# A change to a kernel

A Trainium2 kernel in Tile. Each change is traced through the code before it is run; then its result is given, and at the end why.

## The inputs

From the reference program:

~~~python
D_MODEL = 1024
BATCH = 1
SEQ = 512
DEPTH = 1
HEAD_DIM = 64
FOX_HEADS = 8
FOX_WIDTH = FOX_HEADS * HEAD_DIM
DIFF_HEADS = 4
DIFF_QK_WIDTH = DIFF_HEADS * 2 * HEAD_DIM
DIFF_V_DIM = 2 * HEAD_DIM
DIFF_V_WIDTH = DIFF_HEADS * DIFF_V_DIM
IN_WIDTH = 3 * FOX_WIDTH + FOX_HEADS + 2 * DIFF_QK_WIDTH + DIFF_V_WIDTH + 2 * D_MODEL
MEM_LEN = 256
CROSS_HEADS = 4
CROSS_WIDTH = CROSS_HEADS * HEAD_DIM
N_GROUPS = 4
EXPERTS_PER_GROUP = 8
N_EXPERTS = N_GROUPS * EXPERTS_PER_GROUP
TOP_K = 2
D_FF_EXPERT = 512
MOE_BLOCK = 256
Q_BLOCK = 128
ROPE_THETA = 10000.0
NORM_EPS = 1e-6
SUBLN_EPS = 1e-5
FGATE_BIAS_INIT = 3.0
kernel_name = 'hybrid_fox_diffattn_hmoe_block'
~~~

The reference program's inputs, by name, type and shape:

~~~text
x: float32 [1, 512, 1024]
mem: float32 [1, 256, 1024]
positions: int32 [1, 512]
g_mix: float32 [1, 1024]
w_in: float32 [1, 1024, 5128]
b_fgate: float32 [1, 8]
w_branch_a: float32 [1, 512, 1024]
w_branch_b: float32 [1, 512, 1024]
w_out: float32 [1, 1024, 1024]
lambda_q1: float32 [1, 64]
lambda_k1: float32 [1, 64]
lambda_q2: float32 [1, 64]
lambda_k2: float32 [1, 64]
g_diff_sub: float32 [1, 128]
g_cross: float32 [1, 1024]
g_mem: float32 [1, 1024]
w_cq: float32 [1, 1024, 256]
w_ckv: float32 [1, 1024, 512]
w_co: float32 [1, 256, 1024]
g_ffn: float32 [1, 1024]
w_group: float32 [1, 1024, 4]
b_group: float32 [1, 4]
w_expert: float32 [1, 1024, 32]
b_expert: float32 [1, 32]
w_exp_gate: float32 [1, 32, 1024, 512]
w_exp_up: float32 [1, 32, 1024, 512]
w_exp_down: float32 [1, 32, 512, 1024]
g_final: float32 [1024]
~~~

## The kernel

This version passes the check below. Parts that the changes do not touch are left out, as marked.

~~~python
import math
from contextlib import ExitStack
from fractions import Fraction
import concourse.bass as bass
import concourse.tile as tile
from concourse import mybir
from concourse.bass import ds
from concourse._compat import with_exitstack
F32 = mybir.dt.float32
F32R = mybir.dt.float32r
BF = mybir.dt.bfloat16
I32 = mybir.dt.int32
AF = mybir.ActivationFunctionType
OP = mybir.AluOpType
AX = mybir.AxisListType
P = 128
D = 1024
S = 512
NT = S // P
KD = D // P
MEM = 256
NE = 32
CAP = 64
QUAD = 4
NEG = -1.0e30
# ... lines 26 to 35 stand in the diff
def tile_hybrid_block(
    ctx: ExitStack,
    tc: tile.TileContext,
    x, mem, positions, g_mix, w_in, b_fgate, w_branch_a, w_branch_b, w_out,
    lambda_q1, lambda_k1, lambda_q2, lambda_k2, g_diff_sub, g_cross, g_mem,
    w_cq, w_ckv, w_co, g_ffn, w_group, b_group, w_expert, b_expert,
    w_exp_gate, w_exp_up, w_exp_down, g_final, inv_freq, out,
):
    nc = tc.nc
    V, A, PE, G = nc.vector, nc.scalar, nc.tensor, nc.gpsimd
    cp = ctx.enter_context(tc.tile_pool(name="cp", bufs=1))
    pgp = ctx.enter_context(tc.tile_pool(name="pgp", bufs=NPG))
    ps = ctx.enter_context(tc.tile_pool(name="ps", bufs=1, space=bass.MemoryType.PSUM))
    ctx.enter_context(tc.manual_schedule())
    wstack, cstack = ExitStack(), ExitStack()
    c2 = cstack.enter_context(tc.tile_pool(name="c2", bufs=1, side="right"))
    c1 = wstack.enter_context(tc.tile_pool(name="c1", bufs=1))
    wk = wstack.enter_context(tc.tile_pool(name="wk", bufs=2))
    def page(shape, dt, name):
        return pgp.tile(list(shape), dt, name=name, tag="pg")
    bufs = {"w": 7, "pt": 5, "xn": 3, "tiny": 32, "ld": NLD}
    def work(shape, dt, name, tag="w"):
        return wk.tile(list(shape), dt, name=name, tag=tag, bufs=bufs[tag])
    def half(shape, dt, name):
        return work(shape, dt, name, "pt")
    def big(name, shape=(P, D), dt=F32, tag="xn"):
        return work(shape, dt, name, tag)
    def tiny(shape, name, dt=F32):
        return work(shape, dt, name, "tiny")
    def bank(name, tag):
        return ps.tile([P, 512], F32, name=name, tag=tag, bufs={"a": 2, "s": 4, "y": 2}[tag])
# ... lines 67 to 70 left out
    X = [page([P, 2, D], F32, f"x{i}") for i in range(2)]
    def xt(t):
        return X[t // 2][:, t % 2]
    def gvec(src, name, tag="xn"):
        t = big(name, tag=tag)
        nc.sync.dma_start(t, bcast(src, D))
        return t
    A.preload_act_table_set("natural_log_exp_and_others")
    for j in range(2):
        nc.sync.dma_start(xt(0)[:, 512 * j:512 * j + 512], xv[:, 0, 512 * j:512 * j + 512])
    gb = gvec(g_mix, "gb_mix")
    class Stream:
        def __init__(self):
            self.spec, self.raw, self.hl = [], {}, {}
# ... lines 85 to 87 left out
            self.scale, self.new, self.land, self.ahead = {}, {}, {}, {}
        def add(self, src, k, n):
            self.spec.append((src, k, n))
            return len(self.spec) - 1
        def load(self, upto):
            while self.loaded < min(upto, 2 * len(self.spec), self.done + self.ahead.get(self.loaded // 2, NLD)):
# ... lines 94 to 104 left out
                if i in self.scale:
                    G.tensor_tensor(raw, raw, self.scale[i][:, sl, None].to_broadcast([P, k // 2, n]), op=OP.mult)
                self.loaded += 1
        def split(self, upto):
            while self.done < min(upto, 2 * len(self.spec)):
                i, j = divmod(self.done, 2)
                self.load(self.done + 1)
                _, k, n = self.spec[i]
                if j == 0:
                    self.hl[i] = [self.new.get((i, u), page)([P, k, n], F32R, f"w{u}{i}") for u in "hl"]
                hi, lo = self.hl[i]
                sl = slice(j * k // 2, (j + 1) * k // 2)
                split(hi[:, sl], lo[:, sl], self.raw[self.done], G if self.done in self.pool else V)
                self.done += 1
                self.load(self.done + 4)
        def use(self, i, j=0):
            self.split(2 * i + 1 + j)
            self.next = 2 * i + 3 + j
            if not self.lazy:
                self.more()
            return self.hl[i]
        def more(self):
            self.split(self.next)
    def split(hi, lo, src, E=V):
        A.activation(hi, src, AF.Copy)
        E.tensor_tensor(lo, src, hi.bitcast(F32), op=OP.subtract)
    W = Stream()
    def wcols(col):
        return W.add(wv[:, :, col:col + 256], KD, 256)
# ... lines 134 to 148 left out
    nc.sync.dma_start(xt(1), xv[:, 1])
    W.load(2)
    for t in range(2, NT):
        nc.sync.dma_start(xt(t), xv[:, t])
    jp = c1.tile([P, P], F32, name="jp")
    G.iota(jp, pattern=[[1, P]], base=0, channel_multiplier=-1, allow_small_or_imprecise_dtypes=True)
    identf = cp.tile([P, P], F32, name="identf")
    V.tensor_scalar(identf, jp, 0.0, None, op0=OP.is_equal)
    epsd = cp.tile([P, 1], F32, name="epsd")
# ... lines 158 to 162 left out
    lg_r = c1.tile([P, KD, 8], F32, name="lg_r")
    def small(src, shape, apl, name, dt=F32):
        t = c1.tile(shape, dt, name=name)
# ... lines 166 to 175 left out
    gcc = c1.tile([P, KD], F32, name="gcc")
    nc.gpsimd.dma_start(gcc, g_cross[0].rearrange("(k p) -> p k", p=P))
    gfc = cp.tile([P, KD], F32, name="gfc")
    nc.gpsimd.dma_start(gfc, g_ffn[0].rearrange("(k p) -> p k", p=P))
    gfn = cp.tile([P, KD], F32, name="gfn")
    nc.gpsimd.dma_start(gfn, g_final.rearrange("(k p) -> p k", p=P))
    wr = c2.tile([P, KD, 36], F32, name="wr")
# ... lines 183 to 189 left out
        G.tensor_scalar(v, ss, inv_n, eps, op0=OP.mult, op1=OP.add)
# ... lines 191 to 204 left out
        V.scalar_tensor_tensor(t, yf, v, yf, op0=OP.mult, op1=OP.mult)
        V.tensor_scalar(t, t, -0.5, 1.5, op0=OP.mult, op1=OP.add)
        y2 = tiny([P, 1], f"{name}_z")
        V.tensor_tensor(y2, yf, t, op=OP.mult)
        return y2
    def rms_stat(src, name, pool=False, halves=False):
        junk = work([P, D], BF, name + "_j")
# ... lines 212 to 221 left out
        A.activation(ln, ss, AF.Ln, scale=1.0 / D, bias=epsd)
        r0 = tiny([P, 1], name + "_r0")
        A.activation(r0, ln, AF.Exp, scale=-0.5)
        v = tiny([P, 1], name + "_v")
        if not pool:
            V.tensor_scalar(v, ss, 1.0 / D, 1e-6, op0=OP.mult, op1=OP.add)
            return newton(r0, v, name)
        G.tensor_scalar(v, ss, 1.0 / D, 1e-6, op0=OP.mult, op1=OP.add)
        t, y = tiny([P, 1], name + "_t"), tiny([P, 1], name + "_z")
        G.tensor_tensor(t, r0, v, op=OP.mult)
        G.tensor_tensor(t, t, r0, op=OP.mult)
        G.tensor_scalar(t, t, -0.5, 1.5, op0=OP.mult, op1=OP.add)
        G.tensor_tensor(y, r0, t, op=OP.mult)
        return y
    def rms(src, g, name, n=1, r=None):
        r = r or rms_stat(src, name, halves=n > 1)
        xn = big(name + "_n")
        for j in range(n):
            sl = slice(D // n * j, D // n * (j + 1))
# ... lines 241 to 245 left out
    def mm3(o, lh, ll, rh, rl, first, last):
        PE.matmul(o, lh, rh, start=first, stop=False)
        PE.matmul(o, lh, rl, start=False, stop=False)
        PE.matmul(o, ll, rh, start=False, stop=last)
    def gemm(o, nk, lh, ll, rh, rl, mid=None):
        for k in range(nk):
            if mid is not None and 2 * k == nk:
                mid()
            mm3(o, lh(k), ll(k), rh(k), rl(k), k == 0, k == nk - 1)
    HH = [page([P, 4, S], F32R, f"hh{q}") for q in range(2)]
    HL = [page([P, 4, S], F32R, f"hl{q}") for q in range(2)]
    def hk(H, k, sl=slice(0, S)):
        return H[k // 4][:, k % 4, sl]
    fv = page([P, NT, 512], F32, "fv")
    def nat_unit(chunk, t, dst, d0, name, nt=1, mid=None):
        wh, wl = W.use(chunk, t // 2)
        o = bank(f"{name}p{t}", "a")
        for i in range(nt):
            sl = slice((t + i) * P, (t + i + 1) * P)
            gemm(o[:, 256 * i:256 * i + 256], KD, lambda k: hk(HH, k, sl), lambda k: hk(HL, k, sl),
                 lambda k: wh[:, k, :], lambda k: wl[:, k, :], mid)
        return lambda: A.activation(dst[:, t:t + nt, d0:d0 + 256],
                                    o[:, 0:256 * nt].rearrange("p (t d) -> p t d", d=256), AF.Copy)
    def t_unit(chunk, j, evac, name):
        wh, wl = W.use(chunk, j)
        o = bank(f"{name}p{j}", "a")
        sl = slice(j * P, (j + 1) * P)
        gemm(o, KD, lambda k: wh[:, k, sl], lambda k: wl[:, k, sl], lambda k: hk(HH, k), lambda k: hk(HL, k))
        return lambda: evac(j, o)
    xn = [rms(xt(0), gb, "nx0", 2)]
    def h_trans(t):
        pts = []
        for q in range(2):
            pt = bank(f"tx{t}{q}", "s")
            t4(pt, xn[t][:, q * 512:(q + 1) * 512])
            pts.append(pt.rearrange("p (a b) -> p a b", b=P))
        return pts
    def h_split(t, pts):
        sl = slice(t * P, (t + 1) * P)
        for q in range(2):
            split(HH[q][:, :, sl], HL[q][:, :, sl], pts[q])
    def h_next(t):
        pts = h_trans(t)
        r = rms_stat(xt(t + 1), f"nx{t + 1}") if t + 1 < NT else None
        h_split(t, pts)
        if r is not None:
            xn.append(rms(xt(t + 1), gb, f"nx{t + 1}", r=r))
# ... lines 293 to 296 left out
    W.split(1)
    h_split(0, pts)
    xn.append(rms(xt(1), gb, "nx1"))
# ... lines 300 to 343 left out
    A.activation(lna, ea, AF.Ln, bias=1.0)
    logf = work([P, NT, 8], F32, "logf")
    V.scalar_tensor_tensor(logf, zf, 0.0, lna, op0=OP.min, op1=OP.subtract)
    trif = c1.tile([P, P], F32, name="trif")
    V.tensor_scalar(trif, jp, 0.0, None, op0=OP.is_ge)
    identb = c1.tile([P, P], BF, name="identb")
    V.tensor_scalar(identb, jp, 0.0, None, op0=OP.is_equal)
    maskb = c1.tile([P, P], BF, name="maskb")
    V.tensor_scalar(maskb, jp, 0.0, NEG, op0=OP.is_gt, op1=OP.mult)
    ltb = c2.tile([P, P], BF, name="ltb")
    V.tensor_scalar(ltb, jp, 0.0, None, op0=OP.is_ge)
    cT = big("cT", (64, S), F32R)
    jm = c1.tile([64, 8], F32, name="jm")
    G.iota(jm, pattern=[[-1, 8]], base=0, channel_multiplier=1, allow_small_or_imprecise_dtypes=True)
# ... lines 358 to 361 left out
    V.tensor_tensor(sel8, jm, jm2, op=OP.add)
# ... lines 363 to 387 left out
        G.tensor_scalar(gcc, gcc, 0.125, None, op0=OP.mult)
# ... lines 389 to 404 left out
        G.tensor_tensor(k, k, kh, op=OP.subtract)
# ... lines 406 to 413 left out
    def rotary_tables():
        hf = scratch(5)
        G.tensor_scalar(hf, rot["ang"], 0.5, None, op0=OP.mult)
        z2 = scratch(6)
        G.tensor_tensor(z2, hf, hf, op=OP.mult)
# ... lines 419 to 425 left out
        G.tensor_tensor(sp, sp, hf, op=OP.mult)
        cn = horner([(-1.0) ** i / math.factorial(2 * i) for i in range(8)], scratch(10))
        sn = scratch(7)
        G.tensor_tensor(sn, sp, cn, op=OP.mult)
        G.tensor_scalar(sn, sn, 2.0, None, op0=OP.mult)
        cs = scratch(8)
        G.tensor_tensor(cs, sp, sp, op=OP.mult)
# ... lines 433 to 456 left out
        V.scalar_tensor_tensor(lam, es[0], LAM0, es[1], op0=OP.add, op1=OP.subtract)
# ... lines 458 to 464 left out
    class Fox:
# ... lines 466 to 499 left out
        def combine(self):
            ri = tiny([P, 2], f"ri{self.pr}{self.b}")
            V.reciprocal(ri, self.ls)
            for i in range(2):
                p = self.p[i][:, 0:self.n]
                V.tensor_scalar(p, p, ri[:, i:i + 1], None, op0=OP.mult)
# ... lines 506 to 529 left out
    late = []
# ... lines 531 to 556 left out
    class Diff:
# ... lines 558 to 582 left out
        def combine(self):
            g, b, n = self.g, self.b, self.n
            ri = tiny([P, 4], f"dr{g}{b}")
            V.reciprocal(ri, self.ls)
            rl = tiny([P, 4], f"dm{g}{b}")
            V.tensor_scalar(rl, ri, lam, None, op0=OP.mult)
            for u in range(2):
                p1, p2 = self.p[2 * u], self.p[2 * u + 1]
                V.tensor_scalar(p2[:, 0:n], p2[:, 0:n], rl[:, 2 * u + 1:2 * u + 2], None, op0=OP.mult)
                V.scalar_tensor_tensor(p1[:, 0:n], p1[:, 0:n], ri[:, 2 * u:2 * u + 1], p2[:, 0:n],
                                       op0=OP.mult, op1=OP.subtract)
# ... lines 594 to 622 left out
        def scale(self):
# ... lines 624 to 659 left out
        sl = slice(t * P, (t + 1) * P)
# ... lines 661 to 673 left out
        sl = slice(j * P, (j + 1) * P)
# ... lines 675 to 685 left out
    for c in range(4):
        c_ga.append(wcols(3080 + 256 * c))
        if c % 2 == 1:
            c_wa.append(W.add(wbr[0][:, :, 256 * (c - 1):256 * (c + 1)], 4, 512))
    for c in range(4):
        c_gb.append(wcols(4104 + 256 * c))
        if c == 3:
            for i in range(2):
                c_kv[i] = W.add(ckv[:, :, 256 * i:256 * i + 256], KD, 256)
        if c % 2 == 1:
            c_wb.append(W.add(wbr[1][:, :, 256 * (c - 1):256 * (c + 1)], 4, 512))
    GT = {}
    def gate_unit(br_, c, j):
        key = (br_, c // 2)
        if key not in GT:
            GT[key] = page([P, 4, S], F32, f"g{br_}{c // 2}")
        d = GT[key][:, 2 * (c % 2) + j]
        return t_unit((c_ga, c_gb)[br_][c], j, lambda j, o: A.activation(d, o, AF.Tanh, scale=0.5), f"w{br_}{c}")
    MH, ML = {}, {}
    def branch_unit(br_, c, j):
# ... lines 706 to 708 left out
        sl = slice(j * P, (j + 1) * P)
        gemm(o, 4, lambda k: wh[:, k, sl], lambda k: wl[:, k, sl], lambda k: YH[:, k, :], lambda k: YL[:, k, :])
        def evac():
# ... lines 712 to 715 left out
            if not MH:
                for i in range(2):
                    MH[i] = page([P, KD, S // 2], F32R, f"mh{i}")
                    ML[i] = page([P, KD, S // 2], F32R, f"ml{i}")
            V.tensor_tensor(ga, ga, GT[0, c][:, j], op=OP.add)
            for i in range(2):
                sl = slice(i * S // 2, (i + 1) * S // 2)
                A.activation(MH[i][:, 4 * c + j], ga[:, sl], AF.Copy, scale=0.5)
                V.scalar_tensor_tensor(ML[i][:, 4 * c + j], ga[:, sl], 0.5, MH[i][:, 4 * c + j].bitcast(F32),
                                       op0=OP.mult, op1=OP.subtract)
# ... lines 726 to 728 left out
    def u_fv1():
        for t in range(0, NT, 2):
            units.append(lambda t=t: nat_unit(c_fv[1], t, fv, 256, "fv1", 2))
    def u_dv(c):
        for t in range(0, NT, 2):
            units.append(lambda t=t: nat_unit(c_dv[c], t, dv, 256 * c, f"dv{c}", 2))
    u_fv1()
    for w in range(2):
        for j in range(2):
            units.append(lambda w=w, j=j: fox_unit(1, w, j))
    for w in range(2):
        for j in range(2):
            units.append(lambda w=w, j=j: rope_unit(0, w, j))
    u_dv(0)
    for w in range(2):
        for j in range(2):
            units.append(lambda w=w, j=j: rope_unit(1, w, j))
    u_dv(1)
    for br_ in range(2):
        for c in range(4):
            for j in range(2):
                if (br_, c) == (1, 3):
                    units.append(lambda j=j: mem_trans(j))
                units.append(lambda br_=br_, c=c, j=j: gate_unit(br_, c, j))
            if (br_, c) == (0, 3):
                units.append(lambda: mem_load())
            if (br_, c) == (1, 0):
                units.append(lambda: mem_stat())
            if (br_, c) in ((1, 1), (1, 2)):
                units.append(lambda c=c: mem_norm(c - 1))
            if (br_, c) == (1, 3):
                for i in range(2):
                    for j in range(2):
                        units.append(lambda i=i, j=j: kv_unit(i, j))
            if c % 2 == 1:
                for j in range(4):
                    units.append(lambda br_=br_, c=c, j=j: branch_unit(br_, c // 2, j))
    wov = w_out[0].rearrange("(k p) n -> p k n", p=P)
    c_wo = [W.add(wov[:, :, 256 * c:256 * c + 256], KD, 256) for c in range(4)]
    c_cq = W.add(w_cq[0].rearrange("(k p) n -> p k n", p=P), KD, 256)
    W.scale[c_cq] = gcc
    c_co = W.add(w_co[0].rearrange("(k p) n -> p k n", p=P), 2, D)
# ... lines 771 to 774 left out
    def unit():
        ev = None
        while ev is None:
            ev = units.pop()()
        return ev
    prev = fin = done = rows = None
    W.lazy = True
    Fox(0, 0).prep()
    for n, it in enumerate(its):
        it.scores()
        it.soft()
        while late:
            late.pop(0)()
        fe = rows() if rows is not None else None
        ev = unit()
        if fe is not None:
            fe()
        fin2 = prev.av() if prev is not None else None
# ... lines 793 to 804 left out
        it.combine()
        if fin is not None and isinstance(done, Diff):
            done.scale()
        W.more()
        if isinstance(it, Diff):
            ev()
            while late:
                late.pop(0)()
            ev = unit()
            W.more()
# ... lines 815 to 824 left out
        if n == 15:
            YB["h"] = page([P, 4, S], F32R, "ybh")
            YB["l"] = page([P, 4, S], F32R, "ybl")
        done, prev, fin = prev, it, fin2
# ... lines 829 to 832 left out
    fin2 = prev.av()
# ... lines 834 to 837 left out
    prev.scale()
# ... lines 839 to 841 left out
    while units:
        unit()()
        if len(units) == 4:
            X = [page([P, 2, D], F32, f"xr{i}") for i in range(2)]
            for i in range(2):
                nc.sync.dma_start(X[i], xv[:, 2 * i:2 * i + 2])
        if len(units) < 4:
            W.split(2 * c_wo[1] + 2 - len(units))
    A.preload_act_table_set("natural_log_exp_and_others")
    wstack.close()
    pg2 = ctx.enter_context(tc.tile_pool(name="pg2", reuse_waits="tile", bufs=NPG2))
    gq = ctx.enter_context(tc.tile_pool(name="gq", reuse_waits="tile", bufs=1))
    wk = wstack.enter_context(tc.tile_pool(name="wk2", reuse_waits="tile", bufs=2))
    bufs = {"w": 1, "tiny": 32, "q": 2, "qt": 1, "y": 1, "hT": 2, "R": NT}
    def page2(shape, dt, name):
        return pg2.tile(list(shape), dt, name=name, tag="pg2")
    W.new[c_co, "h"] = page2
    def out_unit(t, c, *more):
        wh, wl = W.hl[c_wo[c]]
        o = {}
        for u in (t, *more):
            o[u] = bank(f"wop{c}{u}", "a")[:, 0:256]
            for k in range(KD - 1 if more else KD):
                out_part(o[u], u, wh, wl, k)
        for u in (t, *more):
            if more:
                out_part(o[u], u, wh, wl, KD - 1)
            xs = xt(u)[:, 256 * c:256 * c + 256]
            V.tensor_tensor(xs, o[u], xs, op=OP.add)
    def out_part(o, t, wh, wl, k):
        sl = slice(t % 2 * P, (t % 2 + 1) * P)
        mm3(o, MH[t // 2][:, k, sl], ML[t // 2][:, k, sl], wh[:, k, :], wl[:, k, :], k == 0, k == KD - 1)
    CX = {}
    def x_stat(t, name, pool=False):
        CX[name, t] = rms_stat(xt(t), f"{name}{t}", pool)
    def cross_trans(t):
        CX["h", t] = c = page2([P, 2, KD, P], F32R, f"chl{t}")
        pts = [bank(f"tc{t}{q}", "s") for q in range(2)]
        for q in range(2):
            t4(pts[q], xt(t)[:, q * 512:(q + 1) * 512])
        for q in range(2):
            split(c[:, 0, 4 * q:4 * q + 4], c[:, 1, 4 * q:4 * q + 4], pts[q].rearrange("p (a b) -> p a b", b=P))
    def cross_q(t):
        c = CX["h", t]
        wh, wl = W.hl[c_cq]
        o = bank(f"cq{t}", "a")[:, 0:256]
        gemm(o, KD, lambda k: c[:, 0, k], lambda k: c[:, 1, k], lambda k: wh[:, k, :], lambda k: wl[:, k, :])
        CX["q", t] = q = work([P, 256], F32, f"cqn{t}", "q")
        A.activation(q, o, AF.Copy, scale=CX["nc", t])
    def cross_qt(t):
# ... lines 892 to 894 left out
        split(q[:, 0], q[:, 1], pt[:, 0:256].rearrange("p (a b) -> p a b", b=P))
    def cross_scores(t):
        CX["s", t] = banks = [bank(f"cs{t}{i}", "s") for i in range(2)]
        q, k = CX["qt", t], M["k"]
        for m in range(2):
            for u, w in ((0, 0), (0, 1), (1, 0)):
                for i in range(2):
                    r = slice(64 * i, 64 * i + 64)
                    PE.matmul(banks[i][:, m * MEM:(m + 1) * MEM], q[r, u, m], k[r, 2 * w + m], start=(m + u + w == 0),
                              stop=(u == 1), skip_group_check=True)
    def cross_soft(t):
        mx = tiny([P, 4], f"cmx{t}")
        CX["l", t] = ls = tiny([P, 4], f"cls{t}")
        CX["pp", t] = pp = page2([P, 2, 2, S], F32, f"cp{t}")
        CX["p", t] = p = [pp[:, 0, i].rearrange("p (m k) -> p m k", m=2) for i in range(2)]
        for i in range(2):
            b = CX["s", t][i]
            V.tensor_reduce(mx[:, 2 * i:2 * i + 2], b.rearrange("p (m k) -> p m k", m=2), axis=AX.X, op=OP.max,
# ... lines 913 to 923 left out
    def cross_ptrans(t):
        CX["pt", t] = r = []
        for i in range(2):
# ... lines 927 to 930 left out
            r.append(w)
    def cross_av(t):
# ... lines 933 to 941 left out
        split(y[:, 0], y[:, 1], yo[:, 0:256].rearrange("p (a b) -> p a b", b=P))
    def cross_out(t):
        wh, wl = W.hl[c_co]
        y = CX["yT", t]
        for c in range(2):
            o = bank(f"co{t}{c}", "a")
            sl = slice(512 * c, 512 * c + 512)
            gemm(o, 2, lambda k: y[:, 0, k], lambda k: y[:, 1, k], lambda k: wh[:, k, sl], lambda k: wl[:, k, sl])
# ... lines 950 to 967 stand in the diff
            pt = bank(f"tr{t}{q}", "s")
            t4(pt, xt(t)[:, q * 512:(q + 1) * 512])
            (V.tensor_copy if q == 0 else A.copy)(hT[:, 4 * q:4 * q + 4].rearrange("p a b -> p (a b)"), pt)
    def router(t):
        hT = CX["hT", t]
        o = bank(f"lg{t}", "y")
        for k in range(KD):
            PE.matmul(o[0:36, 0:P], wr[:, k], hT[:, k], start=(k == 0), stop=(k == KD - 1))
# ... lines 976 to 978 left out
    def router_t(t):
        o = bank(f"lgt{t}", "y")
        PE.transpose(o[:, 0:36], CX["lT", t], identf[0:36, 0:36])
        V.scalar_tensor_tensor(L[:, t], o[:, 0:36], CX["nf", t], br, op0=OP.mult, op1=OP.add)
    def iota(shape, pattern, base, mult, name, pool=cp):
        t = pool.tile(shape, F32, name=name)
        G.iota(t, pattern=pattern, base=base, channel_multiplier=mult, allow_small_or_imprecise_dtypes=True)
        return t
    down4 = iota([P, 4], [[-1, 4]], 8, 0, "down4", c2)
    down32 = iota([P, NE], [[-1, NE]], 64, 0, "down32", c2)
    slot_f = iota([P, CAP], [[1, CAP]], 1, 0, "slot_f")
# ... lines 990 to 992 left out
    G.tensor_tensor(slot_p, slot_p, ge64, op=OP.add)
    identr = cp.tile([NE, NE], BF, name="identr")
    G.tensor_copy(identr, identf[0:NE, 0:NE])
    Mb = c2.tile([P, NT, NE], BF, name="Mb")
    Wh = [cp.tile([P, NT, NE], F32, name=f"Wh{i}") for i in range(2)]
    mm_ = cp.tile([P, NT, 3], F32, name="mm_")
    def route(t):
        R = work([P, 4, NE + 4], F32, f"R{t}", "R")
        el, ec, pn, e2 = (R[:, i, 0:NE] for i in range(4))
        g1, gp = R[:, 0, NE:NE + 4], R[:, 1, NE:NE + 4]
        gi, k0, k1 = (R[:, 2, NE + i:NE + i + 1] for i in range(3))
# ... lines 1004 to 1010 left out
        def top(k, v):
            return lambda: V.tensor_reduce(k, v, axis=AX.X, op=OP.max)
        def compare(out, v, k, op, by=None):
            return lambda: V.tensor_scalar(out, v, k, by, op0=op, **({} if by is None else {"op1": OP.mult}))
        return [
            top(mg, L[:, t, 0:4]),
            ranked(g1, L[:, t, 0:4], mg, down4),
            top(gi, g1),
            compare(gp, g1, gi, OP.not_equal, -3.0e38),
            masked(el, L[:, t, 4:36], gp[:, :, None].to_broadcast([P, 4, 8]), m0),
# ... lines 1021 to 1035 left out
    rk = cp.tile([P, NT, NE], F32, name="rk")
    GQ, XG = {}, {}
    def ranks(t):
        if t == 0:
            CX["pr"] = bank("pr", "y")
        for u in range(t + 1):
            PE.matmul(CX["pr"][:, t * NE:(t + 1) * NE], ltb if u == t else onesb, Mb[:, u], start=(t == 0),
                      stop=(u == t), skip_group_check=True)
        V.tensor_tensor(rk[:, t], CX["pr"][:, t * NE:(t + 1) * NE], Mb[:, t], op=OP.mult)
    def onehot(q, t):
        if t == 0:
# ... lines 1047 to 1056 stand in the diff
                      start=(first and u == "h"), stop=(t == NT - 1 and u == "l"), skip_group_check=True)
    def gather0(t, i):
        if t == 0 and i == 0:
            CX["g0"] = [bank(f"ga{i}", "s") for i in range(4)]
# ... lines 1061 to 1073 stand in the diff
                for u, w in enumerate((w_exp_gate, w_exp_up)):
                    src = w[0, e] if isinstance(e, int) else w[0][ds(e, 1)].rearrange("o k f -> (o k) f")
                    nc.sync.dma_start(t[:, u], src.rearrange("(k p) f -> p k f", p=P)[:, 2 * i:2 * i + 2])
            else:
                t = new([P, 2, D], F32, f"dn{i}")
                src = w_exp_down[0, e] if isinstance(e, int) else w_exp_down[0][ds(e, 1)].rearrange("o k f -> (o k) f")
                nc.sync.dma_start(t, src.rearrange("(k p) f -> p k f", p=P)[:, 2 * (i - 4):2 * (i - 4) + 2])
            return t
        def load(self, new):
            while self.next in EARLY:
                self.next += 1
            if self.next < 6 * NE:
                self.pool[self.next] = new
                self.one(self.next, new)
                self.next += 1
        def one(self, n, new):
            p, r = divmod(n, 12)
            a, i = (r // 4, r % 4) if r < 8 else (r % 2, 4 + (r - 8) // 2)
            if n < 6 * NE - 4:
                self.pages[2 * p + a, i] = self.fetch(new, 2 * p + a, i)
                return
            self.pages[2 * p + a, i] = new([P, 2, D], F32, f"dn{i}")
            if n < 6 * NE - 1:
                return
            es = (2 * p, 2 * p + 1)
            for j in range(2):
                sl = slice(512 * j, 512 * j + 512)
                for i in (4, 5):
                    for k in (slice(0, 1), slice(1, 2)) if (j, i) == (1, 5) else (slice(0, 2),):
                        for e in es:
                            src = w_exp_down[0, e].rearrange("(k p) f -> p k f", p=P)
# ... lines 1105 to 1111 stand in the diff
        W.use(c_wo[c], 1)
        if c == 0:
            out_unit(0, c, 1)
        else:
            out_unit(0, c)
            out_unit(1, c)
    W.split(2 * c_cq + 2)
    for step in """T0 N0 U20 Q0 U21 K0 T1 N1 U30 U22 W Q1 S0 M0 K1 U23 U31 N2 T2 S1 P0 Q2 M1 U32 A0 U33 K2 T3 O0 N3 S2
# ... lines 1120 to 1127 stand in the diff
        elif f == "E":
            EX.load(page)
        elif f == "W":
            W.split(2 * c_co + 2)
        elif f == "z":
            route_step(t)
        elif f == "g":
            gather0(t, int(step[3]))
        elif f == "M":
# ... lines 1137 to 1143 stand in the diff
        EX.load(page2 if 10 <= n < 10 + NPG2 else page)
    pr = CX["pr"]
    for u in range(NT):
        PE.matmul(pr[:, NT * NE:NT * NE + NE], onesb, Mb[:, u], start=False, stop=(u == NT - 1),
                  skip_group_check=True)
    whl = cp.tile([P, NT, NE, 2], F32R, name="whl")
    cnti = cp.tile([1, NE + 1], I32, name="cnti")
    wstack.close()
    cstack.close()
    mk = ctx.enter_context(tc.tile_pool(name="mk", reuse_waits="tile", bufs=2))
# ... lines 1154 to 1160 stand in the diff
        A.activation(ge, ge, AF.Exp)
        gw = mt([P, NT], "gw", bufs=1)
        V.tensor_reduce(gw, ge, axis=AX.X, op=OP.add)
        ex = mt([P, NT], "ex", bufs=1)
        V.tensor_tensor(ex, mm_[:, :, 1], mm_[:, :, 0], op=OP.subtract)
        A.activation(ex, ex, AF.Exp)
        V.scalar_tensor_tensor(gw, ex, 1.0, gw, op0=OP.add, op1=OP.mult)
        V.reciprocal(gw, gw)
        V.tensor_tensor(ex, gw, ex, op=OP.mult)
        for o, w in zip(Wh, (gw, ex)):
            V.tensor_tensor(o, o, w[:, :, None].to_broadcast([P, NT, NE]), op=OP.mult)
        V.tensor_tensor(Wh[0], Wh[0], Wh[1], op=OP.add)
        split(whl[:, :, :, 0], whl[:, :, :, 1], Wh[0])
        cnt = mt([1, NE + 1], "cnt", F32, 1)
        V.tensor_copy(cnt[:, 0:NE], pr[0:1, NT * NE:NT * NE + NE])
        V.tensor_reduce(cnt[:, NE:NE + 1], pr[0:1, NT * NE:NT * NE + NE], axis=AX.X, op=OP.max)
        V.tensor_copy(cnti, cnt)
    WS = {}
    mA = mt([P, 5, 256], "A", F32, 1)
# ... lines 1180 to 1198 stand in the diff
        gather_out(q, kb, o)
    def slot_weights(q):
        o = bank("ws", "s")
        for i in range(2):
            for t in range(NT):
                PE.matmul(o[:, 4 * i:4 * i + 4], GQ[q][:, t, 2 * i:2 * i + 2].rearrange("p e s -> p (e s)"),
                          whl[:, t, QUAD * q + 2 * i:QUAD * q + 2 * i + 2].rearrange("p e u -> p (e u)"),
                          start=(i + t == 0), stop=(t == NT - 1), skip_group_check=True)
        w = mt([P, 2], "ws")
        for a in range(2):
            r = slice(CAP * a, CAP * a + CAP)
            V.tensor_reduce(w[r], o[r, 0:8].rearrange("p (i a u) -> p i a u", a=2, u=2)[:, :, a], axis=AX.X, op=OP.add)
        WS[2 * q], WS[2 * q + 1] = w[:, 0:1], w[:, 1:2]
    def gate_up(gu, xg, w, i):
        for j in range(2):
            for f in range(2):
                PE.matmul(gu[64 * f:64 * f + 64, :], xg(2 * i + j), w[:, :, j, 256 * f:256 * f + 256],
                          start=(i + j == 0), stop=(i + j == 4))
    def silu_mul(gu, th, h):
        A.activation(th, gu[:, 0:256], AF.Tanh, scale=0.5)
        V.scalar_tensor_tensor(th, th, 1.0, gu[:, 0:256], op0=OP.add, op1=OP.mult)
        V.tensor_tensor(h, th, gu[:, 256:512], op=OP.mult)
        return h
    def hidden_t(h, hT):
        pt = bank("pth", "s")
        t4(pt, h, 2)
        A.activation(hT.rearrange("p a b s -> p (a b s)"), pt[:, 0:256], AF.Copy, scale=0.5)
        return hT
    def slot4(t):
        return t.rearrange("p (a b s) -> p a b s", a=2, b=2)
    def down(hT, w, f, y, js=(0, 1)):
        for j in js:
            for a in range(len(hT)):
                PE.matmul(y[j][64 * a:64 * a + 64, :], hT[a][:, f % 2, f // 2], w(a, f)[:, f % 2, 512 * j:512 * j + 512],
                          start=(f == 0), stop=(f == 3))
    def down_out(y, ws, rows, y2=None, js=(0, 1)):
        y2 = y2 or mt([P, 2, 2, FF], "Y", F32R, 1)
        yh, yl = y2[:, 0], y2[:, 1]
        for j in js:
# ... lines 1238 to 1262 stand in the diff
        for a in range(2):
            PE.matmul(o[64 * a:64 * a + 64, :], identr[:, 2 * p + a:2 * p + a + 1].to_broadcast([NE, CAP]), rkT,
                      start=True, stop=True)
        oh = mt([P, S], "ohT", F32R, 1)
        V.tensor_scalar(oh, o, slot_p, None, op0=OP.is_equal)
        return oh
    def ranks_t():
        prt = bank("prt", "y")
        for t in range(NT):
# ... lines 1272 to 1278 stand in the diff
                ce = nc.values_load(cnti[0:1, ds(e, 1)], min_val=0, max_val=S)
                with tc.If(ce > CAP):
                    pages = [EX.fetch(page2 if i < spare else page, e, i) for i in range(6)]
# ... lines 1282 to 1288 stand in the diff
                    V.tensor_copy(wte, whl[:, :, ds(e, 1)].rearrange("p t o u -> p t (o u)"))
                    for c in range(1, S // CAP):
                        with tc.If(ce > c * CAP):
                            V.tensor_scalar(rke, rke, -float(CAP), None, op0=OP.add)
                            g = so[:, 0:256].rearrange("p (t s) -> p t s", t=NT)
# ... lines 1294 to 1313 stand in the diff
                            V.tensor_reduce(wse, ow[0:CAP, 0:2], axis=AX.X, op=OP.add)
                            po = bank("poh", "s")
                            for t in range(NT):
                                PE.transpose(po[0:CAP, t * P:(t + 1) * P], g[:, t].bitcast(F32), identf)
                            V.tensor_copy(oh, po[0:CAP, :])
                            gu = bank("guo", "y")
                            for i in range(4):
                                gate_up(gu, lambda k: xg[:, k], pages[i], i)
                            hT = [hidden_t(silu_mul(gu, sa[:, 768:1024], sa[:, 768:1024]), slot4(sa[:, 256:512]))]
                            y = [bank(f"ydo{j}", "y") for j in range(2)]
                            for f in range(4):
                                down(hT, lambda a, f: pages[4 + f // 2], f, y)
# ... lines 1326 to 1332 stand in the diff
        PE.matmul(b, identf, at(t)[:, 512:], start=True, stop=False)
# ... lines 1334 to 1340 stand in the diff
            gather0(NT - 1, i + 1)
        for i in [0, 1] if i == 0 else [i + 1] if i < 3 else []:
            for j in range(2):
                gather_out(0, 2 * i + j, CX["g0"][i][:, 256 * j:256 * j + 256])
    gfin = []
    def gain_rows():
        dg = page([P, KD, P], F32, "dg")
        ones = mA[:, 4, 0:P]
        G.memset(ones, 1.0)
        V.tensor_tensor(dg, identf[:, None, :].to_broadcast([P, KD, P]), gfn[:, :, None].to_broadcast([P, KD, P]),
                        op=OP.mult)
        gfin.append(gq.tile([P, D], F32, name="gfin", tag="G"))
        for j in range(2):
            o = bank(f"gf{j}", "s")
            PE.matmul(o, ones, dg[:, 4 * j:4 * j + 4].rearrange("p a b -> p (a b)"), start=True, stop=True)
            A.activation(gfin[0][:, 512 * j:512 * j + 512], o, AF.Copy)
    prev = None
# ... lines 1358 to 1363 stand in the diff
            sl = slice((2 * qi + a) * CAP, (2 * qi + a + 1) * CAP)
            gu = bank(f"gu{e}", "a")
            for i in range(4):
                if e == 0:
# ... lines 1368 to 1412 stand in the diff
    st = mt([P, NT, 8], "st", bufs=1)
    y2 = mt([P, 2, 2, FF], "Y", F32R, 1)
    def down_half(j, fs=range(4)):
        for f in fs:
            down(hT, lambda a, f: EX.pages[2 * p + a, 4 + f // 2], f, y, (j,))
    def rows(o, t, j, first):
        for u in range(2):
            PE.matmul(o, oh[:, t * P:(t + 1) * P], y2[:, u, j], start=first and u == 0, stop=(u == 1))
    def half_sum(t):
        b = bank(f"cl{t}", "sass"[t])
        rows(b, t, 0, True)
        xs = at(t)[:, 0:512]
        V.tensor_tensor(xs, b, xs, op=OP.add)
    def half_stat(t):
        xs = at(t)[:, 0:512]
        if t < NT // 2:
            A.activation(junk, xs, AF.Square, accum_out=st[:, t, 0:1])
        else:
            V.tensor_tensor_reduce(junk2, xs, xs, 1.0, 0.0, OP.mult, OP.add, st[:, t, 0:1])
        G.tensor_scalar(st[:, t, 2:3], st[:, t, 0:1], 1.0 / D, 1e-6, op0=OP.mult, op1=OP.add)
    def half_gain(t):
        xs = at(t)[:, 0:512]
        G.tensor_tensor(xs, xs, gfin[0][:, 0:512], op=OP.mult)
    def last(t):
        if t == NT - 1:
            x_bank(t)
        rows(xb[t], t, 1, False)
        s1, q, ln, r0 = (st[:, t, i:i + 1] for i in range(1, 5))
        A.activation(junk, xb[t], AF.Square, accum_out=s1)
        A.activation(ln, s1, AF.Ln, scale=1.0 / D, bias=q)
        A.activation(r0, ln, AF.Exp, scale=-0.5)
    def factor(t):
        s1, q, _, r0, v, w, r = (st[:, t, i:i + 1] for i in range(1, 8))
        E = V if t in (0, NT - 1) else G
        E.tensor_scalar(v, s1, 1.0 / D, q, op0=OP.mult, op1=OP.add)
# ... lines 1448 to 1451 left out
    def norm(t):
        r = st[:, t, 7:8]
        xo = page([P, D], F32, "xo")
        if t == 0:
            V.tensor_scalar(xo[:, 0:512], at(t)[:, 0:512], r, None, op0=OP.mult)
        else:
            A.activation(xo[:, 0:512], at(t)[:, 0:512], AF.Copy, scale=r)
        V.scalar_tensor_tensor(xo[:, 512:], xb[t], r, gfin[0][:, 512:], op0=OP.mult, op1=OP.mult)
        for sl in (slice(0, 512), slice(512, D)) if t in (0, NT - 1) else (slice(0, D),):
# ... lines 1461 to 1500 left out
def kernel(**inputs):
# ... lines 1502 to 1509 left out
    for name in _INS + ['inv_freq']:
        a = _np.ascontiguousarray(given[name])
        arrays[f"in_{name}_dram"] = a
        args.append(nc.dram_tensor(f"in_{name}_dram", a.shape, _mybir.dt.from_np(a.dtype), kind="ExternalInput").ap())
    for i, (shape, dtype) in enumerate(_OUTS):
        dt = _mybir.dt.from_np(_np.dtype(dtype))
        args.append(nc.dram_tensor(f"out_{i}_dram", shape, dt, kind="ExternalOutput").ap())
# ... lines 1517 to 1521 left out
~~~

## The check

Each version is built for the chip and then run in the instruction-level simulator with its race detector on. The run must end, and the outputs must be finite and agree with the reference within bounds. A version can fail by a data race, a semaphore race, a deadlock, NaN or inf, wrong values, a read of memory that it has not written, or a refusal by the build. The simulator fills memory that was never written with NaN and refuses most reads of bytes that still belong to an earlier tile. Tile gives a tile its slot at its first write; tiles of one tag take their slots in the order in which the code first writes them, while other ready work may be reordered; a deadlock over slots is found when the kernel is built. The race detector takes semaphore waits and drains, with what follows from them, as order. Queue order serves between TensorE's matmuls and transposes, except in the row-tile case below; on another engine it does not order a compute instruction's write after an earlier compute instruction's read, whatever the distance. It also counts as data races, when nothing orders them, two engines on one PSUM bank and 32-partition quadrant, reads included; two matmuls from different row tiles of one tiling mode into one bank and quadrant; and two Pool instructions in which different Q7 cores both read or both write the same 16 partitions, the cores being counted from each operand's start partition. A wait on an engine's compute instruction covers its earlier compute instructions. Most reads of SBUF or PSUM bytes last written under another tensor's name are refused, padding included.

## Change 1, to the kernel above

~~~diff
--- before.py
+++ after.py
@@ -26,10 +26,8 @@
 NPG = 18
 NLD = 3
 NPG2 = 4
-RING = 17
+RING = 15
 EARLY = {10: "Z", 11: "Y"}
-KEPT = (12,)
-GK = 1
 FF = 512
 LAM0 = 0.8 - 0.6 * math.exp(-0.0)
 @with_exitstack
@@ -950,18 +948,16 @@
             xs = xt(t)[:, sl]
             V.tensor_tensor(xs, o, xs, op=OP.add)
     L = cp.tile([P, NT, 36], F32, name="L")
-    rhl = cp.tile([P, NT, 2], F32R, name="rhl")
     def ffn_split(t):
         if t % 2 == 0:
             for u in "hl":
                 CX[u, t // 2] = page([P, 2, D], F32R, f"hn{u}{t // 2}")
         h, l = CX["h", t // 2][:, t % 2], CX["l", t // 2][:, t % 2]
-        A.activation(h, xt(t), AF.Copy)
-        G.tensor_tensor(l, xt(t), h.bitcast(F32), op=OP.subtract)
+        r = CX["nf", t]
+        A.activation(h, xt(t), AF.Copy, scale=r)
+        V.scalar_tensor_tensor(l, xt(t), r, h.bitcast(F32), op0=OP.mult, op1=OP.subtract)
     def ffn_stat(t):
         x_stat(t, "nf", True)
-        G.tensor_copy(rhl[:, t, 0:1], CX["nf", t])
-        G.tensor_tensor(rhl[:, t, 1:2], CX["nf", t], rhl[:, t, 0:1].bitcast(F32), op=OP.subtract)
     def x_trans(t):
         CX["hT", t] = hT = work([P, KD, P], F32, f"hT{t}", "hT")
         for q in range(2):
@@ -1047,10 +1043,6 @@
             GQ[q] = gq.tile([P, NT, QUAD, CAP], F32R, name="G", tag="G")
         V.tensor_tensor(GQ[q][:, t], rk[:, t, QUAD * q:QUAD * q + QUAD, None].to_broadcast([P, QUAD, CAP]),
                         slot_f[:, None, :].to_broadcast([P, QUAD, CAP]), op=OP.is_equal)
-    def slot_norm(q, t, o):
-        for u in range(2):
-            PE.matmul(o, rhl[:, t, u:u + 1].to_broadcast([P, P]), GQ[q][:, t].rearrange("p e s -> p (e s)"),
-                      start=(t + u == 0), stop=(t + u == NT))
     def gather(q, kb, t, o, first):
         for u in "hl":
             PE.matmul(o, CX[u, t // 2][:, t % 2, kb * P:(kb + 1) * P], GQ[q][:, t].rearrange("p e s -> p (e s)"),
@@ -1061,13 +1053,10 @@
         o = CX["g0"][i].rearrange("p (j s) -> p j s", j=2)
         for j in range(2):
             gather(0, 2 * i + j, t, o[:, j], t + j == 0)
-    def norm0(t):
-        if t == 0:
-            CX["rs0"] = bank("rs0", "a")
-        slot_norm(0, t, CX["rs0"][:, 0:QUAD * CAP])
     class Experts:
         def __init__(self):
             self.pages, self.pool, self.next = {}, {}, 0
+            self.early = {}
         def fetch(self, new, e, i):
             if i < 4:
                 t = new([P, 2, 2, FF], F32, f"gu{i}")
@@ -1105,7 +1094,7 @@
                             nc.sync.dma_start(self.pages[e, i][:, k, sl], src[:, 2 * (i - 4):2 * (i - 4) + 2][:, k, sl])
         def used(self, *ns):
             for n in ns:
-                if n not in EARLY and n not in KEPT:
+                if n != max(EARLY):
                     self.load(self.pool[n])
     EX = Experts()
     for c in range(4):
@@ -1120,8 +1109,8 @@
         M2 Q3 P1 X0 K3 F0 A1 S3 M3 P2 R0 O1 L0 P3 F1 z0.0 A2 X1 z0.1 A3 O2 z0.2 z0.3 R1 O3 L1 z0.4 z0.5 z1.0
         E E E E H0 z0.6 H1 z1.1 z1.2 F3 X2 z0.7 z0.8 z1.3 z1.4 z0.9 z0.10 z1.5 z0.11 z1.6 z1.7 z0.12 z0.13 F2 z1.8
         R2 X3 L2 r0 z1.9 o0 H2 z2.0 z1.10 z1.11 z2.1 z1.12 z2.2 z2.3 z2.4 z1.13 R3 g0.0 z2.5 z2.6 r1 L3 z2.7
-        z2.8 g0.1 z3.0 z2.9 o1 z2.10 n0 z3.1 g0.3 z2.11 H3 z3.2 z2.12 z2.13 g0.2 g1.3 z3.3 r2 z3.4 g1.0 g1.1
-        z3.5 z3.6 n1 o2 z3.7 z3.8 z3.9 g1.2 z3.10 z3.11 g2.0 z3.12 z3.13 g2.1 g2.3 r3 g2.2 o3 n2""".split():
+        z2.8 g0.1 z3.0 z2.9 o1 z2.10 z3.1 g0.3 z2.11 H3 z3.2 z2.12 z2.13 g0.2 g1.3 z3.3 r2 z3.4 g1.0 g1.1
+        z3.5 z3.6 o2 z3.7 z3.8 z3.9 g1.2 z3.10 z3.11 g2.0 z3.12 z3.13 g2.1 g2.3 r3 g2.2 o3""".split():
         f, t = step[0], int(step[1]) if len(step) > 1 else 0
         if f == "U":
             out_unit(t, int(step[2]))
@@ -1137,7 +1126,7 @@
             cross_soft(t)
             cross_scale(t)
         else:
-            {"N": lambda t: x_stat(t, "nc"), "F": ffn_stat, "r": ranks, "n": norm0, "o": lambda t: onehot(0, t), "X": x_trans, "T": cross_trans, "Q": cross_q, "K": cross_qt, "S": cross_scores, "P": cross_ptrans,
+            {"N": lambda t: x_stat(t, "nc"), "F": ffn_stat, "r": ranks, "o": lambda t: onehot(0, t), "X": x_trans, "T": cross_trans, "Q": cross_q, "K": cross_qt, "S": cross_scores, "P": cross_ptrans,
              "A": cross_av, "O": cross_out, "H": ffn_split, "R": router,
              "L": router_t}[f](t)
     for n in range(len(EX.pool), RING):
@@ -1154,7 +1143,8 @@
     def mt(shape, name, dt=F32, bufs=2):
         return mk.tile(list(shape), dt, name=name, tag=name, bufs=bufs)
     for n, tag in EARLY.items():
-        EX.one(n, lambda shape, dt, name: mk.tile(list(shape), dt, name=name, tag=tag, bufs=1))
+        EX.pool[n] = lambda shape, dt, name, tag=tag: mt(shape, tag, dt, 1)
+        EX.one(n, EX.pool[n])
     def weights():
         ge = mt([P, NT, 4], "ge", bufs=1)
         V.tensor_tensor(ge, L[:, :, 0:4], mm_[:, :, 2:3].to_broadcast([P, NT, 4]), op=OP.subtract)
@@ -1180,19 +1170,8 @@
     def gather_out(q, kb, o):
         if kb == 0:
             XG[q] = XG[q - 1] if q else page([P, KD, QUAD * CAP], F32, "xg")
-        V.scalar_tensor_tensor(XG[q][:, kb], o, gfc[:, kb:kb + 1], XG["r"], op0=OP.mult, op1=OP.mult)
-    def slots_norm(q):
-        XG["r"] = r = mA[:, 4]
-        if q == 0:
-            o = CX["rs0"]
-        else:
-            o = bank("rs", "s")
-            for t in range(NT):
-                slot_norm(q, t, o[:, 0:QUAD * CAP])
-        A.activation(r, o[:, 0:QUAD * CAP], AF.Copy)
+        A.activation(XG[q][:, kb], o, AF.Copy, scale=gfc[:, kb:kb + 1])
     def gather_all(q, kb):
-        if kb == 0:
-            slots_norm(q)
         o = bank(f"ga{kb}", "s")[:, 0:QUAD * CAP]
         for t in range(NT):
             gather(q, kb, t, o, t == 0)
@@ -1238,25 +1217,16 @@
             A.activation(yh[rows, j], y[j][rows], AF.Copy, scale=ws)
             V.scalar_tensor_tensor(yl[rows, j], y[j][rows], ws, yh[rows, j].bitcast(F32), op0=OP.mult, op1=OP.subtract)
         return yh[rows], yl[rows]
-    acc = []
-    def at(t):
-        return acc[t // 2][:, t % 2]
-    def combine(y, oh, t, first=False):
+    at = xt
+    def combine(y, oh, t):
         banks = [bank(f"cb{j}", "s") for j in range(2)]
-        if first and t % 2 == 0:
-            acc.append(mt([P, 2, D], "Z", F32, 1) if t == 0 else page2([P, 2, D], F32, "acc1"))
         for u in range(2):
             for j in range(2):
                 PE.matmul(banks[j], oh[:, t * P:(t + 1) * P], y[u][:, j], start=(u == 0), stop=(u == 1))
         for j in range(2):
             sl = slice(512 * j, 512 * j + 512)
             xs = at(t)[:, sl]
-            if first:
-                h, l = (CX[u, t // 2][:, t % 2, sl].bitcast(F32) for u in "hl")
-                V.tensor_tensor(xs, banks[j], h, op=OP.add)
-                G.tensor_tensor(xs, xs, l, op=OP.add)
-            else:
-                V.tensor_tensor(xs, banks[j], xs, op=OP.add)
+            V.tensor_tensor(xs, banks[j], xs, op=OP.add)
     rkT = mA[0:NE, 3].bitcast(BF)
     def slots_t(p):
         o = bank("oh", "s")
@@ -1272,7 +1242,7 @@
             PE.transpose(prt[0:NE, t * P:(t + 1) * P], rk[:, t], identf)
         A.activation(rkT, prt[0:NE, :], AF.Copy)
     def overflow():
-        spare = NPG2 - 1 - sum(EX.pool[n] is page2 for n in range(6 * NE - 8, 6 * NE))
+        spare = NPG2 - sum(EX.pool[n] is page2 for n in range(6 * NE - 8, 6 * NE))
         mreg = nc.values_load(cnti[0:1, NE:NE + 1], min_val=0, max_val=S)
         with tc.If(mreg > CAP):
             with tc.For_i(0, NE, 1) as e:
@@ -1282,7 +1252,7 @@
                     sa = page([P, 1024], F32, "sa")
                     so = page([P, 1024], F32R, "oho")
                     oh = so[0:CAP, 256:768]
-                    sb = mA[:, 4, 0:16 + CAP]
+                    sb = mA[:, 2, 0:16]
                     rke, wse = sb[:, 0:NT], sb[0:CAP, 4:5]
                     V.tensor_copy(rke, rk[:, :, ds(e, 1)].rearrange("p t o -> p (t o)"))
                     wte = so[:, 768:776].rearrange("p (t u) -> p t u", u=2)
@@ -1294,20 +1264,13 @@
                             V.tensor_tensor(g, rke[:, :, None].to_broadcast([P, NT, CAP]),
                                             slot_f[:, None, :].to_broadcast([P, NT, CAP]), op=OP.is_equal)
                             xg = sa[:, 256:768].rearrange("p (k s) -> p k s", k=KD)
-                            o = bank("rso", "s")[:, 0:CAP]
-                            for t in range(NT):
-                                for u in range(2):
-                                    PE.matmul(o, rhl[:, t, u:u + 1].to_broadcast([P, P]), g[:, t], start=(t + u == 0),
-                                              stop=(t + u == NT))
-                            rsb = sb[:, 16:16 + CAP]
-                            V.tensor_copy(rsb, o)
                             for kb in range(KD):
                                 o = bank("gao", "s")[:, 0:CAP]
                                 for t in range(NT):
                                     for u in "hl":
                                         PE.matmul(o, CX[u, t // 2][:, t % 2, kb * P:(kb + 1) * P], g[:, t],
                                                   start=(t == 0 and u == "h"), stop=(t == NT - 1 and u == "l"))
-                                V.scalar_tensor_tensor(xg[:, kb], o, gfc[:, kb:kb + 1], rsb, op0=OP.mult, op1=OP.mult)
+                                V.tensor_scalar(xg[:, kb], o, gfc[:, kb:kb + 1], None, op0=OP.mult)
                             ow = bank("wso", "s")
                             for t in range(NT):
                                 PE.matmul(ow[0:CAP, 0:2], g[:, t], wte[:, t], start=(t == 0), stop=(t == NT - 1))
@@ -1326,7 +1289,6 @@
                             y = down_out(y, wse, slice(0, CAP))
                             for t in range(NT):
                                 combine(y, oh, t)
-    norm0(NT - 1)
     xb = {}
     def x_bank(t):
         xb[t] = b = bank(f"xb{t}", "assy"[t])
@@ -1334,7 +1296,6 @@
     def first_rows(i):
         if i == 0:
             gather0(NT - 1, 0)
-            slots_norm(0)
         if i == 1:
             ranks_t()
         if i < 3:
@@ -1358,6 +1319,7 @@
     for p in range(NE // 2):
         q, qi = divmod(p, 2)
         more = q + 1 < NE // QUAD
+        final = not more and qi == 1
         h = []
         for a in range(2):
             e = 2 * p + a
@@ -1368,45 +1330,45 @@
                     first_rows(i)
                 gate_up(gu, lambda k: XG[q][:, k, sl], EX.pages[e, i], i)
                 EX.used(12 * p + 4 * a + i)
-                if a == 0 and prev is not None:
-                    combine(prev[0], prev[1], i, p == 1)
-                if e == 1 and i == 1:
-                    slot_weights(0)
-                    for t in range(NT):
-                        onehot(1, t)
-                if a == 1 and i == 1:
-                    hT = [hidden_t(h[0], slot4(mA[:, 1]))]
                 if e == NE - 1 and i == 0:
                     overflow()
-                if e == NE - 3 and i == 1:
-                    gain_rows()
-                if e == NE - 1 and i > 0:
-                    x_bank(i - 1)
             if e == 0:
                 weights()
-            h.append(silu_mul(gu, mA[:, 0], mA[:, 0]))
-            if a == 0:
-                oh = slots_t(p)
-            if more and qi == 0 and a == 0 and p > 0:
+            h.append(silu_mul(gu, mA[:, 4 * a], mA[:, 4 * a]))
+            if a == 0 and more and qi == 0 and p > 0:
                 for t in range(NT):
                     onehot(q + 1, t)
-        late = range(GK, KD) if more and qi == 1 else ()
+            if a == 0 and final:
+                gain_rows()
+                for t in range(NT):
+                    combine(*prev, t)
+        hT = [hidden_t(h[0], slot4(mA[:, 1]))]
+        if p == 0:
+            slot_weights(0)
+            for t in range(NT):
+                onehot(1, t)
+        late = more and qi == 1
+        for t in range(NT):
+            if late:
+                for kb in (2 * t, 2 * t + 1):
+                    gather_all(q + 1, kb)
+            if final and t < 3:
+                x_bank(t)
+            elif prev is not None and not final:
+                combine(*prev, t)
+            if t == 1:
+                hT.append(hidden_t(h[1], slot4(mA[:, 2])))
         if late:
-            for kb in range(GK):
-                gather_all(q + 1, kb)
-        hT.append(hidden_t(h[1], slot4(mA[:, 2])))
+            slot_weights(q + 1)
+        oh = slots_t(p)
         y = [bank(f"yd{j}", "y") for j in range(2)]
-        if not more and qi == 1:
+        if final:
             break
         for f in range(4):
             down(hT, lambda a, f: EX.pages[2 * p + a, 4 + f // 2], f, y)
             if f % 2 == 1:
                 EX.used(12 * p + 8 + f // 2 * 2, 12 * p + 9 + f // 2 * 2)
         prev = (down_out(y, WS[p], slice(0, P)), oh)
-        for kb in late:
-            gather_all(q + 1, kb)
-        if late:
-            slot_weights(q + 1)
     A.preload_act_table_set("natural_log_exp_and_others")
     ov = out[0].rearrange("(t p) d -> p t d", p=P)
     junk, junk2 = (page([P, 512], BF, f"junk{i}") for i in range(2))
~~~

### Trace

1. The hunks, in order.
- Constants: `RING` 17 to 15; `KEPT` and `GK` go.
- `ffn_split`/`ffn_stat`: the norm factor `CX["nf", t]` now scales h and l; tile `rhl` goes.
- `slot_norm` and `norm0` go, with PSUM bank `rs0` (tag a).
- `Experts`: `early` is added; `used` skips only unit 11.
- Step list: n0, n1, n2 go.
- Early units: `EX.pool[10]` and `EX.pool[11]` are set, with `mt` tags Z and Y.
- `gather_out`: ScalarE copy with scale `gfc`; `slots_norm` goes.
- `at = xt`; `combine` loses `first`; the `acc` tiles go.
- `overflow`: `spare`, `sb = mA[:, 2, 0:16]`, no `rsb`.
- Main loop: h in `mA[:, 4 * a]`; hidden_t, combine, slots_t, slot_weights, gain_rows and x_bank are moved.

2. Normalised split. `A.activation(h, xt(t), AF.Copy, scale=r)` takes a [P,1] SBUF pointer, which the Trainium skill's ScalarE page allows. `V.scalar_tensor_tensor(l, xt(t), r, h.bitcast(F32), op0=OP.mult, op1=OP.subtract)` gives x*r - h; all operands are in SBUF from partition 0, so no quadrants differ. h + l is x*r, so the gather yields normalised rows and `gfc` supplies the gain. The old product o*gfc*rs equals this up to rounding.

3. Is the factor written before H, and does its tiny slot last? Steps run F0 ... F1 ... H0, H1, then F3, F2, H2, H3, so each F precedes its H. `tiny` has 32 slots. From F0 to H0 come M3 (mx, ls, plus left-out lines), A1 to A3 (left out) and F1 (about six tiles). The printed part is near eight. From F3 to H3 comes F2, about six. The printed allocations stay far under 32, and all H steps precede `wstack.close()`.

4. Stale names. `rhl`, `slot_norm`, `slots_norm`, `norm0`, `XG["r"]`, `acc`, `KEPT` and `GK` have every printed reader removed. `combine(y, oh, t)` in overflow and `combine(*prev, t)` both match the new signature.

5. Ring, by hand. The four E steps load units 0 to 3. `range(4, 15)` gives n = 4..9, units 4..9 on `page`; then `next` skips 10 and 11, n = 10..13 are units 12..15 on `page2`, and n = 14 is unit 16 on `page`. So `page` holds 11 weights and `page2` holds 4. Units 10 and 11 go to Z and Y. Next is 17.

6. Page count. Tag pg has 18 slots. The residual pages `xr0`, `xr1` now live to the end: 2. hn pages: 4. Ring: 11. That is 17; `xg`, first written in `first_rows(0)`, is the 18th. The earlier W, M and branch pages end with their cross and out readers, all before this. Does `dg` need a 19th? It comes at e = 30, so the ring must be draining by then; the rotation decides.

7. Rotation. `used(0)` loads 17, ..., `used(10)` loads 27 into Z through `EX.pool[10]`, `used(11)` loads nothing, `used(12)` loads 28. From there unit n loads n + 16, with n mod 16 equal to 11 on Z, 12..15 on page2, 0..10 on page. A middle case: used(100) loads 116, both 4 mod 16, page. Unit 191 is loaded by used(175), which is p = 14, a = 1, i = 3. The last four pages, 188..191, are first written at that call, in order 188, 189, 190, 191, with no other page2 tile between. At e = 30 after its four gates the live pg units are 184, 185, 186, so `dg` has a slot.

8. Z and Y shapes. Unit 10 is dn [P,2,D], 8192 bytes; unit 27 is r = 3, a gu [P,2,2,FF], 8192 bytes; one slot serves both, and the write waits for the earlier tile. Unit 11 sits in Y; its last reader is `down` at p = 0, f = 3, before `down_out` first writes Y. That is why `n != max(EARLY)` must skip 11, and it does.

9. Overflow pages. Units 184..191 hold four page2, so `spare` is 0: six fetched pages plus `sa` and `so`, eight from pg. Free pg: 11 less units 185 and 186 is 9 (184 was read by the gate just before). It fits. Y: the previous y2 was consumed by the combine after e = 30. `mA[:, 2]` held hT[1] of p = 14, whose downs are done; the p = 15 hT[1] is written only later. `rke` is columns 0..3 and `wse` column 4, inside 16.

10. mA regions in a pair. 0: h of a = 0; 4: h of a = 1; 1 and 2: transposed; 3: rkT. `ones = mA[:, 4, 0:P]` is written after silu of e = 30 and read by the gain matmuls before silu of e = 31 writes region 4; both lie in one tile, whose accesses Tile tracks. hidden_t(h[0]) now comes after silu of a = 1, but region 0 is not overwritten before that, nor by overflow, which uses `sa`.

11. The one-slot tiles ohT and Y. p = 0: `prev` is None, no combine; slots_t(0) follows `ranks_t` from i = 1. p = 1: all four combines of p = 0 run, then `slots_t(1)`, then `down_out`. p = 15: combines happen after a = 0, then `slots_t(15)`, break. In every trip the last combine precedes the next ohT and Y write, so no slot cycle forms.

12. Gather rotation. GQ[1] is made at p = 0 after `slot_weights(0)`, the last reader of GQ[0]; p > 0 stops a second making. At p = 1 (late) kb runs 0..7 as (2t, 2t+1), then `slot_weights(1)`, before `WS[1]` is used, which comes from q = 0. "ws" has two slots, enough for q and q + 1. GQ[2] follows at p = 2. XG is rewritten after both experts' gates. gfin takes the G slot at e = 30, after GQ[7]'s last read at p = 13.

13. PSUM. Tag a: gu 30 and 31, then xb0 after silu of e = 30 has freed one. Tag s at the end: xb1 and xb2 are held, leaving two for slots_t and the cl banks on that tag. combine takes two and gather_all one, each emptied before the next need. At p = 0, g0's four s banks are emptied in `first_rows` before hidden_t. Tag y: pr and prt make two. The new reader of a gather bank is ScalarE alone.

14. Accumulation. `at = xt` sees the rebound X. combine adds onto the residual after overflow's and p = 14's sums; `x_bank` reads it only after e = 31, i = 0, so all contributions but p = 15 are in, and `rows` adds the last.

15. No fault is found. The riskiest new access is the residual page kept as accumulator in a full pg pool; `RING = 15` closes it, with exactly 18 slots. Second is the reuse of Z, closed by `EX.pool[n]` being set. The forecast is a pass; the remaining doubt is in left-out lines.

Verdict before the run: it passes the check (chance of passing: 88 in 100).

### Result

The version passed the check. It also gave the right result on a Trainium2 chip.

## Why change 1 passed

A near version deadlocked:

~~~text
DeadlockException: Deadlock detected!
Tile dg_7960 (needed by I-7962, InstTensorTensor from kernel.py::1311) is waiting for a slot of tag 'pg' of pool 'pgp' (bufs=18); all of that tag's slots are held by dn4_7722, dn4_7728, dn5_7734, dn5_7740, gu0_7892, gu0_7922, gu1_7895, gu1_7929, gu2_7906, gu2_7936, gu3_7909, hnh0_4984, hnh1_5082, hnl0_4985, hnl1_5083, xg_5259, xr0_3776, xr1_3777.
Tile dn5_7974 (needed by I-7982, InstDMACopy from kernel.py::1094) is waiting for a slot of tag 'pg2' of pool 'pg2' (bufs=4); all of that tag's slots are held by dn4_7954, dn4_7959, gu2_7704, gu3_7711.
[cut]
~~~

From that version to this one:

~~~diff
--- before.py
+++ after.py
@@ -1333,6 +1333,4 @@
                 if e == NE - 1 and i == 0:
                     overflow()
-                if e == NE - 3 and i == 1:
-                    gain_rows()
             if e == 0:
                 weights()
@@ -1342,4 +1340,5 @@
                     onehot(q + 1, t)
             if a == 0 and final:
+                gain_rows()
                 for t in range(NT):
                     combine(*prev, t)
~~~

The tightest place is tag `pg`, with 18 slots. Since `at = xt`, `xr0` and `xr1` stay live as accumulators; with four hn pages and `xg` that is 7, and `RING = 15` puts 11 weight pages on it: 18.

The rule, from the message, is that a tile waits while every slot of its tag is held. In the near version `gain_rows()` ran at e = 29, i = 1. There units 176 to 186 held all 11 (dn4 and dn5 twice, gu0 to gu2 twice, gu3 once), the very list printed for `dg_7960`. Four of them leave only through the pair's `down`, which the code writes later. Likely the vector write of `dg` and the gain matmuls held back the silu and gates behind them, so `gu2_7704` and `gu3_7711` were not released and `dn5_7974` also waited.

Here `gain_rows()` stands under `if a == 0 and final:`. By then the p = 14 downs have released 176 to 179 and the gates of e = 30 have released 180 to 183; 184 to 186 remain, so 10 slots are held.

The original kernel had the early call too. It kept sums in `acc`, off `pg`, and its unit 188, though on `page`, was written only at `used(175)`, leaving `dg` the 18th slot.

The trace in hindsight. The forecast was right. Steps 6 and 7 decided it: the 18-slot sum, the open question of a 19th page, and "the live pg units are 184, 185, 186, so `dg` has a slot". Recounted, they hold, and the message's list confirms 2 + 4 + 1 + 11.

Step 14 is false: "combine adds onto the residual after overflow's and p = 14's sums". The p = 14 `combine` runs after e = 30, before `overflow()`, and the only later `combine` is the one inside `overflow()`; p = 15 goes through `rows`.

Step 15 credits `RING = 15` alone; the near run shows the place of `gain_rows()` matters as much.

The tiny counts of step 3 rested on left-out lines; the pass settles that no deadlock or refusal arose there.

To carry over. When a change keeps pages live longer in a full tag, count the held slots at every other tile of that tag where it is first written, and check that whatever releases a slot is not queued behind that write.
